# A change to a kernel

A Trainium2 kernel in raw Bass. Each change is traced through the code before it is run; then its result is given, and at the end why.

## The inputs

From the reference program:

~~~python
D_MODEL = 1024
BATCH = 1
SEQ = 256
DEPTH = 2
GRID_W = 64
HEAD_DIM = 128
ATTN_WIDTH = D_MODEL
N_HEADS = ATTN_WIDTH // HEAD_DIM
N_KV_HEADS = 2
GROUP = N_HEADS // N_KV_HEADS
KV_WIDTH = N_KV_HEADS * HEAD_DIM
Q_BLOCK = 128
ROPE_THETA = 10000.0
ROPE_HALF = HEAD_DIM // 2
POOL_WINDOWS = (2, 4, 8, 16)
N_POOL_GROUPS = 4
POOL_WIDTH = D_MODEL // 2
POOL_GROUP_DIM = POOL_WIDTH // N_POOL_GROUPS
IN_COLS = ATTN_WIDTH + 2 * KV_WIDTH + POOL_WIDTH + 2 * D_MODEL
N_PEER_HEADS = 8
PEER_QUERY_DIM = 512
SUBKEY_DIM = PEER_QUERY_DIM // 2
N_KEYS = 128
N_EXPERTS = N_KEYS * N_KEYS
PEER_TOPK = 16
TOKEN_BLOCK = 128
N_ADA = 6
EPS = 1e-6
CTX_LEN = 256
N_HEADS_2 = 16
HEAD_DIM_2 = D_MODEL // N_HEADS_2
D_FF = 2816
N_MIXERS = 2
NA_KH_MAX = 8
NA_KW = 16
NA_QC = 16
NA_KBW = 2 * NA_KW
CONV_W = 3
ROPE_BASE = 10000.0
N_MOD = 9
N_NA_LAYERS = (DEPTH + N_MIXERS - 1) // N_MIXERS
N_CONV_LAYERS = DEPTH // N_MIXERS
DN_ALPHA = (2.0 * DEPTH) ** 0.25
LN_EPS = 1e-6
def setup_inputs(seed=0):
    out = dict(first_inputs(seed))
    for name, value in second_inputs(seed + 1).items():
        if name != "x":
            out[name + "_2"] = value
    return out
def setup_inputs(seed=0):
    import zlib
    import numpy as np
    out = dict(_drawn_inputs(seed))
    spreads = {}
    factors = {'ada_b': 3.935,
     'norm_mix_w': 3.745,
     'q_norm_w': 8.0,
     'k_norm_w': 8.0,
     'pool_scale': 4.09,
     'norm_ffn_w': 2.795,
     'ctx_2': 200.0,
     'ada_b_2': 4.44,
     'na_rpb_2': 64.0,
     'c_ctx_2': 8.0}
    for name, (base, spread) in spreads.items():
        noise = np.random.default_rng([zlib.crc32(name.encode()), seed]).standard_normal(out[name].shape)
        drawn = base * np.exp(spread * noise) if base else spread * noise
        out[name] = jnp.asarray(drawn.astype(out[name].dtype))
    for name, factor in factors.items():
        out[name] = (out[name] * factor).astype(out[name].dtype)
    return out
~~~

## The kernel

This version passes the check below. Parts that the changes do not touch are left out, as marked.

~~~python
from collections import namedtuple
import numpy as np
import concourse.bass as bass
from concourse import mybir
from concourse.alu_op_type import AluOpType as ALU
F32 = mybir.dt.float32
F32R = mybir.dt.float32r
U32 = mybir.dt.uint32
ACT = mybir.ActivationFunctionType
AX = mybir.AxisListType
P = 128
D = 1024
KT = D // P
T = 256
TT = T // P
DEPTH = 2
GRID_W = 64
# ... lines 18 to 22 left out
PEER_HEADS, TOPK, KEYS = 8, 16, 128
LISTS = 2 * PEER_HEADS
QK_HEADS = HEADS + KV_HEADS
HEADS2, HEAD_DIM2 = 16, 64
FF_TILES = 22
ROWS = T // GRID_W
NA_KW = 16
RPB_H, RPB_W = 15, 31
ALPHA = (2.0 * DEPTH) ** 0.25
# ... lines 32 to 38 left out
UNIT = 1024
HALF = UNIT // 2
# ... lines 41 to 43 left out
    def put(stage, units, name, columns):
        assert len(units) == len(columns), (stage, len(units), len(columns))
        for k, column in zip(units, columns):
            out[stage, k] = (name, column)
# ... lines 48 to 72 left out
def plan():
# ... lines 74 to 76 left out
    def add(name, units, split, groups=0, source=None, skip=0):
# ... lines 78 to 87 left out
    for l in range(DEPTH):
# ... lines 89 to 96 left out
        add(f"expert_v.{l}", KEYS, True)
    add("ffn.0.0", 3 * FF_TILES, True, FF_TILES)
# ... lines 99 to 109 stand in the diff
    for name, units in (("fold1.0", 48), ("fold1.1", 48), ("fold2", 72 * DEPTH)):
        fold_at[name] = placed
# ... lines 112 to 127 left out
    place = {unit: q for q, unit in enumerate(order)}
# ... lines 129 to 144 left out
def operands_made():
# ... lines 146 to 151 left out
    out, n = {}, 0
    for name, tiles_ in order:
# ... lines 154 to 159 stand in the diff
        out[name] = (at, n)
        at += n
# ... lines 162 to 165 left out
    at, out = 0, {}
# ... lines 167 to 176 left out
class Seen:
    def __init__(self):
        self.at = {}
# ... lines 180 to 186 stand in the diff
    col_at, n_cols = column_places()
    tab_at, _ = table_places()
    def sb(name, shape, dt=F32):
        return ctx.enter_context(nc.sbuf_tensor(name, shape, dt))
    def sem(name):
        return ctx.enter_context(nc.semaphore(name))
    X = sb("X", [P, KT, T])
    XHL = sb("XHL", [P, KT, 2, T], F32R)
    XH, XL = XHL[:, :, 0, :], XHL[:, :, 1, :]
    raw = sb("raw", [P, 4, UNIT])
    wh = sb("wh", [P, 4, HALF], F32R)
    wl = sb("wl", [P, 4, HALF], F32R)
# ... lines 199 to 203 left out
    AH = nc.alloc_sbuf_tensor_at("AH", [P, 2, T], F32R, offset=side_at + 4 * 6 * T)
    AL = nc.alloc_sbuf_tensor_at("AL", [P, 2, T], F32R, offset=side_at + 4 * 8 * T)
# ... lines 206 to 214 left out
    arena = sb("arena", [P, T * KEYS])
# ... lines 216 to 218 left out
    ident = sb("ident", [P, P])
# ... lines 220 to 222 left out
    eps = sb("eps", [P, 1])
# ... lines 224 to 226 left out
        at = 72 * DEPTH if side else 72 * l
        return mod2[:, at + a:at + b]
    scale = sb("scale", [P, KT])
    coef = sb("coef", [P, 2, KT])
    view_coef = sb("view_coef", [P, 2, KT])
    routed = sb("routed", [P, 3, T])
# ... lines 233 to 238 stand in the diff
    def tiles(at, n, w=T):
        return arena[:, at:at + n * w].rearrange("p (n w) -> p n w", w=w)
    def spread(view, n):
        return view.unsqueeze(1).broadcast_to([P, n, view.shape[-1]])
    def column(name, k=0, n=1):
        at = col_at[name][0]
        return cols[:, at + k:at + k + n]
    gates = arena[:, :].rearrange("p (t j) -> p t j", j=KEYS)
    PROJ, SQ, QW, ROT, ROPED, RMS = 0, 8192, 10752, 13312, 15872, 18432
# ... lines 248 to 251 left out
    MODUL, ATTNO, MERGED = 12288, 8192, 14336
# ... lines 253 to 261 left out
    QT, KTL, KTC, TMP, VNAT = 16384, 18432, 22528, 26624, 28672
# ... lines 263 to 268 stand in the diff
    pool_pair = (in_arena("pool_h", [P, POOL_GROUPS, T], POOLX, F32R)[:, :, :],
# ... lines 270 to 281 left out
    c_experts = tiles(SUMS + D, 2, D // 2)
    unread_experts, unread_ffn = tiles(SUMS, 2, D // 2), tiles(QT, 2, D // 2)
# ... lines 284 to 289 stand in the diff
    halves_free = sem("halves_free")
    raw_used = sem("raw_used")
    group_free = sem("group_free")
# ... lines 293 to 296 left out
    stored = sem("stored")
# ... lines 298 to 309 left out
    stat_ready = sem("stat_ready")
    rms_ready = sem("rms_ready")
    m_ready = sem("m_ready")
    xh_ready = sem("xh_ready")
    xl_ready = sem("xl_ready")
    centred = sem("centred")
# ... lines 316 to 318 left out
    dve_step = sem("dve_step")
    act_step = sem("act_step")
    space_free = sem("space_free")
    x_done = sem("x_done")
# ... lines 323 to 360 left out
    evacuated = sem("evacuated")
# ... lines 362 to 365 left out
    view_ready = sem("view_ready")
    head_inverse = sem("head_inverse")
# ... lines 368 to 373 stand in the diff
    BATCHES = T // BATCH
    block = ctx.enter_context(nc.Block())
# ... lines 376 to 379 left out
    CTX_FROM = 103
    def ctx_tile_at(j, late):
        k, rest = divmod(j - late - CTX_FROM, 3)
# ... lines 383 to 385 left out
    def sum_closed(engine, st, half):
        engine.wait_ge(halves_free, SLOTS + 2 * (st.s + st.units - 1) + half + 1)
    @block.sync
    def _(sp):
        seen = Seen()
# ... lines 391 to 428 left out
        for st in stages.values():
# ... lines 430 to 444 left out
            if rounds > 0:
                per = 8 if st.split else 4
                with sp.Fori(0, rounds) as i:
                    for b in range(4):
                        q = st.q + 4 + b
                        s, v = released(q - 4)
                        sp.wait_ge(s, v + per * i)
# ... lines 452 to 454 left out
            for k in range(4 + 4 * max(rounds, 0), st.units):
# ... lines 456 to 465 stand in the diff
        pool.dma_start(cols[:, :], columns).then_inc(prepared, 16)
        pool.dma_start(ident[:, :], tables[:, tab_at["ident"][0]:tab_at["ident"][0] + P]).then_inc(prepared, 16)
        pool.dma_start(iota[:, :], tables[:, tab_at["iota"][0]:tab_at["iota"][0] + P]).then_inc(prepared, 16)
        pool.memset(mean_d[:, :], 1.0 / D).then_inc(constants_set, 1)
        pool.memset(eps[:, :], EPS).then_inc(constants_set, 1)
# ... lines 471 to 509 left out
        pool.dma_start(c_ffn, c_spill[0, :, :].rearrange("p (n w) -> p n w", w=D // 2)).then_inc(ffn_c_loaded, 16)
        pool.wait_ge(space_free, DEPTH)
        pool.dma_start(tiles(CTX, KT), ctx_in).then_inc(tables_loaded, 16)
        pool.dma_start(A(TAB2, 4 * T + P + GRID_W), tables[:, at2:at2 + 4 * T + P + GRID_W]).then_inc(tables_loaded, 16)
        for qb in range(TT):
            for r2 in range(2):
                row = 2 * qb + r2
                dst = arena[64 * r2:64 * r2 + 64, BIAS + qb * HEADS2 * T:BIAS + (qb + 1) * HEADS2 * T]
                pool.dma_start(dst.rearrange("p (h r) -> p h r", h=HEADS2),
# ... lines 519 to 531 stand in the diff
        steps = Steps()
        raws = {}
        def hi(st, k, i=0, per=0):
# ... lines 535 to 542 left out
        def group_done(st, k, i=0, per=0):
            act.wait_ge(halves_free, SLOTS + 2 * (st.s + k + 1) + 2 * per * i)
        def product(st, evacuate=None, a=0, b=None, then=None, opened=False, both=False):
# ... lines 546 to 551 left out
            def step(k, i, per):
                hi(st, k + 1, i, per)
                take(k, i, per)
# ... lines 555 to 578 left out
        def to_arena(at, func=ACT.Copy, scale=1.0):
            def evacuate(k, bank, released):
                act.activation(arena[:, bass.ds(at + k * T, T)], bank[:, 0:T], func, scale=scale)\
                   .then_inc(group_free, 1)
            return evacuate
        def pairs(st, nin, func, hooks=None, then=None, opened=False):
# ... lines 585 to 639 left out
        def operand(ks, source, shift=None, pair=first_pair):
            for k in ks:
                act.wait_ge(m_ready, seen("m_ready"))
                if shift is None:
                    act.activation(pair[0][:, k, :], source[:, k, :], ACT.Copy).then_inc(xh_ready, 1)
                else:
                    act.activation(pair[0][:, k, :], source[:, k, :], ACT.Identity, bias=shift(k)).then_inc(xh_ready, 1)
        def squares(view, sq, semaphore, name):
            for k in range(KT):
                if name is not None:
                    act.wait_ge(semaphore, seen(name))
                act.activation(A(sq + k * T, T), view[:, k, :], ACT.Square).then_inc(squares_ready, 1)
# ... lines 652 to 654 left out
        def take_table(func):
            act.activation(small[:, UNREAD:UNREAD + 1], eps[:, 0:1], func)
        def token_root(bank, func, dst, updates=0):
            if updates:
                act.wait_ge(view_ready, 1 + KT * updates)
            root(bank[:, 0:T], dst)
            take_table(func)
        def copy_sum(st):
            for half in range(2):
                sum_closed(act, st, half)
                act.activation(token_sums[:, 0, HALF * half:HALF * (half + 1)], banks[half][:, :],
                               ACT.Copy).then_inc(sum_copied[0], 1)
# ... lines 667 to 670 left out
        rms = A(RMS, T)
        modul = tiles(MODUL, KT)
# ... lines 673 to 805 left out
        ctx_tiles, modul, rms = tiles(CTX, KT), tiles(TMP, KT), A(RMS2, T)
        def shift_of(l, base, side):
            return lambda k: second_mod(l, base + k, base + k + 1, side)
        shift = lambda k: coef[:, 1, k:k + 1]
        def stream_root(bank, updates):
# ... lines 811 to 821 stand in the diff
            hooks[6 + n] = lambda n=n: operand((2 * n, 2 * n + 1), modul, shift_of(0, 0, 0), second_pair)
        pairs(stages["ffn.0.0"], 2, ACT.Silu, hooks, then=stages["ffn.0.0.x"], opened=True)
        def context_squares():
            seen("stat_ready")
            squares(ctx_tiles, ZSQ, centred, "centred")
        hooks = {-1: lambda: copy_sum(stages["ffn.0.0"]), 1: context_squares, 4: lambda: stream_root(banks[7][:, 0:T], 1)}
# ... lines 828 to 836 left out
        st = stages["kv_ctx"]
# ... lines 838 to 850 left out
        product(st, None, 15, 16, then=stages["qkv"])
        values(st, 2)
        st = stages["qkv"]
        product(st, to_arena(QT), 0, 16)
        product(st, None, 16, 24, then=stages["na_o"])
        values(st, 0)
        before = DEPTH * HEADS
# ... lines 858 to 871 left out
        for n in range(HEADS2):
            for i in range(2):
# ... lines 874 to 876 left out
                act.activation(A(PT2 + (n % 2) * 1024 + i * 512, 512), banks[2 + i][:, :],
                               ACT.Copy).then_inc(pt_copied, 1)
            if n + 2 < HEADS2:
                exps2(n + 2)
# ... lines 881 to 911 stand in the diff
        steps = Steps()
        tt_op = dve.tensor_tensor
        MUL, ADD, SUB = ALU.mult, ALU.add, ALU.subtract
        def step(ins):
            ins.then_inc(dve_step, steps.one())
        def settle():
            dve.wait_ge(dve_step, steps.n)
        def lo(st, k, i=0, per=0):
            s, q = st.s + k, place[st.name, k]
            for half in range(2):
                n = 2 * s + half
                dve.wait_ge(hi_ready, n + 1 + 2 * per * i)
                tt_op(wl[:, n % 4, :], raw[:, q % 4, HALF * half:HALF * (half + 1)], wh[:, n % 4, :].bitcast(F32),
                      SUB).then_inc(lo_ready, 1)
            if (st.name, k) in fold_after:
                fold(st.name, *fold_after[st.name, k])
# ... lines 928 to 946 left out
        def group_done(st, k, i=0, per=0):
            dve.wait_ge(halves_free, SLOTS + 2 * (st.s + k + 1) + 2 * per * i)
        def product(st, evacuate=None, a=0, b=None, then=None, opened=False):
# ... lines 950 to 981 left out
        def residual(factors):
            def evacuate(k, bank):
                dve.scalar_tensor_tensor(X[:, bass.ds(k, 1), :], bank[:, 0:T].unsqueeze(1), factors(k),
                                         X[:, bass.ds(k, 1), :], MUL, ADD).then_inc(group_free, 1)
            return evacuate
        def pairs(st, nin, combine, hooks=None, then=None, opened=False):
# ... lines 988 to 1054 left out
        def rest(ks, source, shift=None, pair=first_pair):
            for k in ks:
                dve.wait_ge(xh_ready, seen("xh_ready"))
                high = pair[0][:, k, :].bitcast(F32)
                if shift is None:
                    tt_op(pair[1][:, k, :], source[:, k, :], high, SUB).then_inc(xl_ready, 1)
                else:
                    dve.scalar_tensor_tensor(pair[1][:, k, :], source[:, k, :], shift(k), high, ADD,
                                             SUB).then_inc(xl_ready, 1)
        def scaled(ks, src, dst, factor, over=None):
# ... lines 1065 to 1070 left out
        def operand(src, dst, factor, shift, over=None, pair=first_pair):
            scaled((0, 1), src, dst, factor, over)
            for k in range(KT):
                rest((k,), dst, shift, pair)
                if k + 2 < KT:
                    scaled((k + 2,), src, dst, factor, over)
        def invert(rms):
            dve.wait_ge(rms_ready, seen("rms_ready"))
            step(dve.reciprocal(rms, rms))
            settle()
# ... lines 1081 to 1086 left out
        def add_bias(l, which, a, b, sides=1):
# ... lines 1088 to 1109 left out
        def modulation(l, base, n, side):
            return second_mod(l, base + 8 * n, base + 8 * (n + 1), side)
        def operand_coefficients(l, base, side, weight, bias=None):
# ... lines 1113 to 1125 left out
        X_ = X[:, :, :]
# ... lines 1127 to 1411 left out
            def gated(j, i=0, more=0):
                dve.wait_ge(h_loaded[j % 4], 16 * (KEYS // 4 * l + j // 4 + 1) + 16 * i)
                tt_op(AP_[:, j % 2, :].unsqueeze(2), HV[:, j % 4, :].unsqueeze(2),
                      gates[:, :, bass.ds(j + more, 1)], MUL).then_inc(gate_done, 1)
# ... lines 1416 to 1460 left out
        ctx_tiles, modul, rms = tiles(CTX, KT), tiles(TMP, KT), A(RMS2, T)
        factor, shift = (lambda k: coef[:, 0, k:k + 1]), (lambda k: coef[:, 1, k:k + 1])
        def stream_coefficients(weight, bias=None):
            step(dve.tensor_scalar(view_coef[:, 0, :], column(weight, 0, KT), ALPHA, None, MUL))
            if bias is None:
                dve.memset(view_coef[:, 1, :], 0.0).then_inc(view_coef_ready, 1)
            else:
                dve.tensor_scalar(view_coef[:, 1, :], column(bias, 0, KT), ALPHA, None, MUL)\
                    .then_inc(view_coef_ready, 1)
            settle()
# ... lines 1471 to 1476 stand in the diff
                tt_op(view[:, k, :], view[:, k, :], banks[6][:, 0:T], SUB).then_inc(centred, 1)
            seen("stat_ready")
        def update_view(ks):
            for k in ks:
                dve.scalar_tensor_tensor(X[:, k, :], X[:, k, :], view_coef[:, 0, k:k + 1], rms, MUL, MUL)\
                   .then_inc(view_step, 1)
        def ffn_combine(j, i, body, bank):
# ... lines 1484 to 1502 left out
        hooks = {-1: last_experts, 5: first_coefficients}
# ... lines 1504 to 1509 left out
        hooks[15] = context_gate
# ... lines 1511 to 1514 left out
        factor_of_sum = lambda k: scale[:, k:k + 1]
# ... lines 1516 to 1522 left out
        hooks = {-1: context_sum, 0: lambda: centre(ctx_tiles), 5: context_inverse, 6: context_normed}
# ... lines 1524 to 1533 left out
        st = stages["kv_ctx"]
        product(st, None, 0, 1)
        dve.wait_ge(view_ready, 1 + KT)
        stream_sum(stages["ffn.0.0.x"], factor_of_sum, X_, evacuated)
        product(st, None, 1, 3)
# ... lines 1539 to 1545 stand in the diff
            piece()
            product(st, None, n, n + 1, then=stages["qkv"])
        st = stages["qkv"]
# ... lines 1549 to 1567 left out
        before = DEPTH * HEADS
# ... lines 1569 to 1592 left out
        for n in range(HEADS2):
# ... lines 1594 to 1596 left out
                maxes2(n + 3)
# ... lines 1598 to 1645 stand in the diff
        def convolve(k):
            dve.wait_ge(group_free, 2 + st.g + 16 + k + 1)
# ... lines 1648 to 1655 left out
            tt_op(modul[:, k, :], conv[:, k, :], b_gate[:, k, :], MUL).then_inc(m_ready, 1)
# ... lines 1657 to 1676 stand in the diff
        acts = [0]
        pe.sem_inc(halves_free, SLOTS)
        pe.sem_inc(onehots_free, 2)
        pe.sem_inc(group_free, 2)
# ... lines 1681 to 1733 left out
        def product(st, a=0, b=None, pair=first_pair, opened=False, merged=False):
# ... lines 1735 to 1764 left out
        def outer(st, k, i, per, moving_h, moving_l, first, final):
            for half in range(2):
                n = 2 * (st.s + k) + half
                pe.wait_ge(lo_ready, n + 1 + 2 * per * i)
                for kk in range(4):
                    o = 4 * half + kk
# ... lines 1771 to 1777 stand in the diff
                for tt in range(TT):
                    out = banks[2 * tt + half][:, :]
                    high, low = AH[:, j, tt * P:(tt + 1) * P], AL[:, j, tt * P:(tt + 1) * P]
# ... lines 1781 to 1786 stand in the diff
                kt = k - (st.units - KT)
                for half in range(2):
                    n = 2 * (st.s + k) + half
                    pe.wait_ge(lo_ready, n + 1)
                    for tt in range(TT):
                        out, at = banks[2 * tt + half][:, :], slice(tt * P, (tt + 1) * P)
                        high, low = pair[0][:, kt, at], pair[1][:, kt, at]
# ... lines 1794 to 1797 left out
        def pairs(st, nin, hooks=None, pair=first_pair, before_acc=None, opened=False):
# ... lines 1799 to 1803 left out
            def first(j, i, body):
                g = st.g + j + 1
                pe.wait_ge(group_free, g + 1 + body * i)
                for c in range(nin):
# ... lines 1808 to 1810 left out
                    else:
# ... lines 1812 to 1818 stand in the diff
                    opening(st, [banks[4 + st.g % 2][:, c * T:(c + 1) * T] for c in range(2)], pair, True)
# ... lines 1820 to 1854 left out
        def column_mean(view, bank, semaphore, name):
            for k in range(KT):
                pe.wait_ge(semaphore, seen(name))
                last = pe.matmul(bank[:, 0:T], mean_d[:, :], view[:, k, :], start=k == 0, stop=k == KT - 1)
            last.then_inc(stat_ready, 1)
        def keep_busy(n, bank):
            for _ in range(n):
                pe.matmul(bank[:, 0:P], mean_d[:, :], mean_d[:, :], start=True, stop=True)
        def mean_square(sq, bank):
            column_mean(tiles(sq, KT), bank, squares_ready, "squares_ready")
# ... lines 1865 to 2028 left out
        ctx_tiles, X_ = tiles(CTX, KT), X[:, :, :]
# ... lines 2030 to 2035 left out
            column_mean(ctx_tiles, banks[6], evacuated, "evacuated")
# ... lines 2037 to 2039 left out
        st = stages["kv_ctx"]
# ... lines 2041 to 2051 left out
        st = stages["qkv"]
# ... lines 2053 to 2069 left out
        before = DEPTH * HEADS
# ... lines 2071 to 2113 left out
        for n in range(HEADS2):
            if n + 3 < HEADS2:
                scores2(n + 3)
# ... lines 2117 to 2143 stand in the diff
    def put(name, value):
        a, w = at[name]
        out[:, a:a + w] = value
# ... lines 2147 to 2153 left out
        half = d // (2 * quarter)
# ... lines 2155 to 2172 left out
    first = np.clip(qc - NA_KW // 2, 0, GRID_W - NA_KW)
# ... lines 2174 to 2176 left out
def tile_units(w):
    n = w.shape[1] // P
    return w.reshape(KT, P, n, P).transpose(2, 1, 0, 3).reshape(n, P, UNIT)
def column_units(w):
    return w.reshape(D, -1, P).transpose(1, 2, 0)
def fill_stream(i):
    stages, _, _, _, _, fold_at, placed = plan()
    stream = np.empty((placed, P, UNIT), np.float32)
    def put(name, units):
        at = stages[name].source
        stream[at:at + len(units)] = units
    for l in range(DEPTH):
# ... lines 2189 to 2199 left out
        for k in range(2):
# ... lines 2201 to 2203 left out
            first = np.where(f == 0, 0, 3 * f - 1)
# ... lines 2205 to 2208 left out
    for l in range(DEPTH):
        stream[fold_at[f"fold1.{l}"]:fold_at[f"fold1.{l}"] + 48] = column_units(i["ada_w"][l])
        stream[fold_at["fold2"] + 72 * l:fold_at["fold2"] + 72 * (l + 1)] = column_units(i["ada_w_2"][l])
# ... lines 2212 to 2220 stand in the diff
    out = np.empty((P, n), np.float32)
    def put(name, v):
        a, w = at[name]
        out[:, a:a + w] = np.asarray(v).reshape(w, P).T
# ... lines 2225 to 2247 left out
def kernel(**inputs):
# ... lines 2249 to 2252 left out
    arrays = {
# ... lines 2254 to 2267 stand in the diff
~~~

## The check

Each version is built for the chip and then run in the instruction-level simulator with its race detector on. The run must end, and the outputs must be finite and agree with the reference within bounds. A version can fail by a data race, a semaphore race, a deadlock, NaN or inf, wrong values, a read of memory that it has not written, or a refusal by the build. The simulator fills memory that was never written with NaN and refuses most reads of bytes that still belong to an earlier tile.

## Change 1, to the kernel above

~~~diff
--- before.py
+++ after.py
@@ -99,11 +99,11 @@
     add("ffn.0.0.x", 3 * FF_TILES, True, FF_TILES, source="ffn.0.0")
     add("kv_ctx", 16, True, 8, source="qkv_matrix", skip=8)
     add("qkv", 24, True, 16, source="qkv_matrix")
-    add("na_o", KT, True, KT)
+    add("na_o", KT, True)
     add("ffn.0.1", 3 * FF_TILES, True, FF_TILES)
     add("ffn.1.0", 3 * FF_TILES, True, FF_TILES)
     add("conv_in", 24, True, 24)
-    add("conv_o", KT, True, KT)
+    add("conv_o", KT, True)
     add("ffn.1.1", 3 * FF_TILES, True, FF_TILES)
     folds = folds_after()
     fold_at = {}
@@ -154,6 +154,8 @@
         n += tiles_
         out[name] = n
     return out
+BOUNDARIES = ("na_o", "ffn.0.1", "ffn.1.0", "conv_o", "ffn.1.1")
+NORM_OF = {"na_o": (0, 1), "ffn.0.1": (0, 2), "ffn.1.0": (1, 0), "conv_o": (1, 1), "ffn.1.1": (1, 2)}
 def column_places():
     at, out = 0, {}
     for name, n in COLUMNS:
@@ -180,7 +182,7 @@
     def __call__(self, name, k=1):
         self.at[name] = self.at.get(name, 0) + k
         return self.at[name]
-def build(nc, ctx, stream, columns, tables, x_in, ctx_in, rpb, c_rows, h_spill, c_spill, out):
+def build(nc, ctx, stream, columns, tables, x_in, ctx_in, rpb, c_rows, norm_rows, h_spill, c_spill, gate_spill, out):
     stages, order, place, spans, folded_units, fold_at, _ = plan()
     fold_after = folds_after()
     made = operands_made()
@@ -233,6 +235,14 @@
     c_kept = sb("c_kept", [P, 2, D // 2])
     small = sb("small", [P, 64])
     UNREAD = 62
+    XT = X[:, :, :].rearrange("p k t -> p (k t)").rearrange("p (n w) -> p n w", w=D)
+    CHUNKS = [(tt, half) for half in range(2) for tt in range(TT)]
+    def tokens_of(c):
+        tt, half = CHUNKS[c]
+        return XT[:, tt, HALF * half:HALF * (half + 1)]
+    def stat(at, n=1):
+        return small[:, at:at + n]
+    TOTAL, LOCAL, SPREAD, APART, BETWEEN, MEAN, VARIANCE, DEVIATION, INVERSE, OFFSET = (0, 4, 8, 12, 14, 16, 18, 20, 22, 24)
     banks = [ctx.enter_context(nc.psum_tensor(f"bank{i}", [P, 512], F32)) for i in range(8)]
     def A(at, n):
         return arena[:, at:at + n]
@@ -263,6 +273,9 @@
     ZSQ = VNAT
     PR2, PT2 = 10240, 12288
     CONV, CU, CT = 16384, 2048, 4352
+    GATE_ROW, GATE_SPREAD = 0, 1024
+    NORM_ROWS = (22528, 24576, 28672, 30720, 6400)
+    GATED, SQUARED = 12288, 14336
     X2HL = in_arena("X2HL", [P, KT, 2, T], X2, F32R)
     first_pair = (XH, XL, XHL[:, :, :, :].rearrange("p k two t -> p k (two t)"))
     second_pair = (X2HL[:, :, 0, :], X2HL[:, :, 1, :], X2HL[:, :, :, :].rearrange("p k two t -> p k (two t)"))
@@ -284,6 +297,13 @@
     token_sums = tiles(SUMS, TT, D)
     def turned_sum(o):
         return banks[(0, 2, 1, 3)[o // 2]][:, (o % 2) * T:(o % 2 + 1) * T]
+    def turned_tile(n, o):
+        return banks[((0, 2, 1, 3), (0, 2, 1, 3), (0, 1, 6, 7), (0, 2, 1, 3))[n][o // 2]][:, (o % 2) * T:(o % 2 + 1) * T]
+    def gate_row(half):
+        return arena[:, GATE_ROW + HALF * half:GATE_ROW + HALF * (half + 1)]
+    def norm_row(n, which, half):
+        at = NORM_ROWS[n] + D * which + HALF * half
+        return arena[:, at:at + HALF]
     raw_ready = [sem(f"raw_ready{i}") for i in range(4)]
     hi_ready = sem("hi_ready")
     lo_ready = sem("lo_ready")
@@ -368,6 +388,25 @@
     turned_used = sem("turned_used")
     inverse_spread = sem("inverse_spread")
     view_coef_ready = sem("view_coef_ready")
+    gate_column = sem("gate_column")
+    gate_spilled = sem("gate_spilled")
+    gate_loaded = sem("gate_loaded")
+    gate_ready = sem("gate_ready")
+    norms_loaded = sem("norms_loaded")
+    base_step = sem("base_step")
+    base_ready = sem("base_ready")
+    base_turned = sem("base_turned")
+    first_tokens = sem("first_tokens")
+    local_mean = sem("local_mean")
+    spread_ready = sem("spread_ready")
+    variance_ready = sem("variance_ready")
+    deviation_ready = sem("deviation_ready")
+    inverse_ready = sem("inverse_ready")
+    normed_first = sem("normed_first")
+    normed_second = sem("normed_second")
+    tile_turned = sem("tile_turned")
+    moved_ready = sem("moved_ready")
+    out_ready = sem("out_ready")
     OPENED = 2
     PAIR_BANKS, SWAP_BANKS = (4, 0), (0, 1, 2, 3, 6, 7, 6, 7)
     SLOTS = 4
@@ -456,10 +495,10 @@
                 q = st.q + k
                 sp.wait_ge(*released(q - 4))
                 sp.dma_start(raw[:, q % 4, :], stream[st.source + k, :, :]).then_inc(raw_ready[q % 4], 16)
-        for k in range(0, KT, 2):
-            sp.wait_ge(x_done, KT * DEPTH + k + 2)
-            sp.dma_start(out[:, k:k + 2, :], X[:, k:k + 2, :]).then_inc(stored, 16)
-        sp.wait_ge(stored, 16 * KT // 2)
+        for c, (tt, half) in enumerate(CHUNKS):
+            sp.wait_ge(out_ready, c + 1)
+            sp.dma_start(out[:, tt, HALF * half:HALF * (half + 1)], tokens_of(c)).then_inc(stored, 16)
+        sp.wait_ge(stored, 16 * len(CHUNKS))
     @block.gpsimd
     def _(pool):
         pool.dma_start(X[:, :, :], x_in).then_inc(x_loaded, 16)
@@ -519,13 +558,37 @@
                                rpb[:, :, (7 - row) * GRID_W:(7 - row + ROWS) * GRID_W]).then_inc(bias_loaded, 16)
         pool.wait_ge(tables_loaded, 64)
         pool.tensor_scalar(tiles(CTX, KT), tiles(CTX, KT), ALPHA, None, ALU.mult).then_inc(view_ready, 1)
-        for n, name in enumerate(("ffn.0.0.x", "qkv", "ffn.0.1", "ffn.1.0", "conv_in", "ffn.1.1")):
+        for n, name in enumerate(("ffn.0.0.x", "qkv")):
             pool.wait_ge(xl_ready, made[name])
             pool.wait_ge(view_coef_ready, n + 1)
             for k in range(KT):
                 pool.wait_ge(view_step, KT * n + k + 1)
                 pool.tensor_scalar(X[:, k, :], X[:, k, :], view_coef[:, 1, k:k + 1], None, ALU.add)\
                     .then_inc(view_ready, 1)
+        def load_gate(n):
+            pool.wait_ge(gate_column, n + 1)
+            pool.dma_start(gate_spill[n, :].rearrange("(p k) -> p k", k=KT), scale[:, :]).then_inc(gate_spilled, 16)
+            pool.wait_ge(gate_spilled, 16 * (n + 1))
+            pool.dma_start(A(GATE_SPREAD, D), gate_spill[n:n + 1, :].broadcast_to([P, D])).then_inc(gate_loaded, 16)
+            pool.wait_ge(gate_loaded, 16 * (n + 1))
+            pool.tensor_copy(A(GATE_ROW, D).rearrange("p (k w) -> p k w", w=P),
+                             A(GATE_SPREAD, D).rearrange("p (w k) -> p k w", k=KT)).then_inc(gate_ready, 1)
+        def load_norm(n):
+            for which in range(2):
+                pool.dma_start(A(NORM_ROWS[n] + D * which, D), norm_rows[2 * n + which:2 * n + which + 1, :]
+                               .broadcast_to([P, D])).then_inc(norms_loaded, 16)
+        load_gate(0)
+        for n, name in enumerate(("ffn.0.1", "ffn.1.0", "conv_in", "ffn.1.1")):
+            pool.wait_ge(xl_ready, made[name])
+            load_norm(n)
+            pool.wait_ge(norms_loaded, 32 * (n + 1))
+            for tt in range(TT):
+                pool.tensor_tensor(XT[:, tt, :], XT[:, tt, :], A(NORM_ROWS[n], D), ALU.mult).then_inc(base_step, 1)
+            for tt in range(TT):
+                pool.wait_ge(base_step, TT * n + tt + 1)
+                pool.tensor_tensor(XT[:, tt, :], XT[:, tt, :], A(NORM_ROWS[n] + D, D), ALU.add).then_inc(base_ready, 1)
+            load_gate(n + 1)
+        load_norm(4)
     @block.scalar
     def _(act):
         seen = Seen()
@@ -811,11 +874,26 @@
             if updates:
                 act.wait_ge(view_ready, 1 + KT * updates)
             root(bank, rms)
-        def layer_norm(updates, func=ACT.Silu):
-            seen("stat_ready")
-            take_table(ACT.Sqrt)
-            squares(X, ZSQ, centred, "centred")
-            token_root(banks[7], func, rms, updates)
+        def token_statistics(n):
+            for c in range(len(CHUNKS)):
+                act.wait_ge(local_mean, len(CHUNKS) * n + c + 1)
+                act.activation(A(SQUARED + HALF * c, HALF), tokens_of(c), ACT.Square, bias=stat(LOCAL + c),
+                               accum_out=stat(SPREAD + c)).then_inc(spread_ready, 1)
+            act.wait_ge(variance_ready, n + 1)
+            act.activation(stat(DEVIATION, TT), stat(VARIANCE, TT), ACT.Sqrt, bias=eps[:, 0:1],
+                           scale=1.0 / D).then_inc(deviation_ready, 1)
+        def boundary(n, func=ACT.Silu):
+            token_statistics(n)
+            act.wait_ge(inverse_ready, n + 1)
+            for half in range(2):
+                part = XT[:, 0, HALF * half:HALF * (half + 1)]
+                act.activation(part, part, ACT.Identity, bias=stat(OFFSET), scale=stat(INVERSE)).then_inc(normed_first, 1)
+            for k in range(KT):
+                act.wait_ge(tile_turned, KT * n + k + 1)
+                act.activation(XH[:, k, :], turned_tile(n, k), ACT.Identity, bias=coef[:, 1, k:k + 1],
+                               scale=coef[:, 0, k:k + 1]).then_inc(xh_ready, 1)
+            if func is not None:
+                take_table(func)
         hooks = {-1: lambda: copy_sum(stages[f"expert_v.{DEPTH - 1}"]), 0: lambda: squares(X, ZSQ, x_done, "x_done"),
                  4: lambda: stream_root(banks[6][:, 0:T], 0)}
         for n in range(4):
@@ -881,31 +959,28 @@
             if n % 2 == 0 and n:
                 head_pair_out(n // 2 - 1)
         head_pair_out(KT - 1)
+        take_table(ACT.Sqrt)
         product(stages["na_o"], then=stages["ffn.0.1"], both=True)
-        layer_norm(2)
-        operand(range(KT), modul, shift)
+        boundary(0)
         pairs(stages["ffn.0.1"], 2, ACT.Silu, then=stages["ffn.1.0"], opened=True)
-        copy_sum(stages["ffn.0.1"])
+        take_table(ACT.Sqrt)
         hi(stages["ffn.1.0"], 1)
-        layer_norm(3)
-        operand(range(KT), modul, shift)
+        boundary(1)
         pairs(stages["ffn.1.0"], 2, ACT.Silu, then=stages["conv_in"], opened=True)
-        copy_sum(stages["ffn.1.0"])
+        take_table(ACT.Sqrt)
         hi(stages["conv_in"], 1)
-        layer_norm(4)
-        operand(range(KT), modul, shift)
-        product(stages["conv_in"], to_arena(CONV), then=stages["conv_o"], opened=True)
-        operand(range(KT), modul)
-        product(stages["conv_o"], then=stages["ffn.1.1"], both=True)
-        layer_norm(5)
-        operand(range(KT), modul, shift)
+        boundary(2, None)
+        st = stages["conv_o"]
+        product(stages["conv_in"], to_arena(CONV), then=st, opened=True)
+        operand((0, 1), modul)
+        for k in range(2, KT):
+            product(st, None, k - 2, k - 1)
+            operand((k,), modul)
+        product(st, None, KT - 2, KT, then=stages["ffn.1.1"], both=True)
+        boundary(3)
         pairs(stages["ffn.1.1"], 2, ACT.Silu, opened=True)
-        copy_sum(stages["ffn.1.1"])
-        layer_norm(6)
-        for k in range(KT):
-            act.wait_ge(centred, seen("centred"))
-            act.activation(X[:, k, :], X[:, k, :], ACT.Identity, bias=column("ln_b.1.2", k),
-                           scale=column("ln_g.1.2", k)).then_inc(x_done, 1)
+        take_table(ACT.Sqrt)
+        token_statistics(4)
     @block.vector
     def _(dve):
         seen = Seen()
@@ -1471,6 +1546,10 @@
         def residual_factor(l, base, side, res):
             step(dve.tensor_scalar(scale[:, :], modulation(l, base, 2, side), res, None, MUL))
             settle()
+        def gate_factor(l, base, res, n):
+            if n:
+                dve.wait_ge(gate_ready, n)
+            dve.tensor_scalar(scale[:, :], modulation(l, base, 2, 0), res, None, MUL).then_inc(gate_column, 1)
         def centre(view, tile_wise=True):
             dve.wait_ge(stat_ready, seen("stat_ready"))
             for k in range(KT):
@@ -1539,7 +1618,10 @@
         operand_coefficients(0, 24, 0, "ln_g.0.0", "ln_b.0.0")
         stream_coefficients("ln_g.0.0", "ln_b.0.0")
         centre(X_)
-        product(st, None, 3, 9)
+        product(st, None, 3, 8)
+        add_bias(0, 2, 40, 48)
+        gate_factor(0, 24, 1.0, 0)
+        product(st, None, 8, 9)
         invert(rms)
         product(st, None, 9, 11)
         for n, piece in pieces(11, X_, rms, shift, second_pair).items():
@@ -1598,48 +1680,111 @@
             if n % 2 == 0 and n:
                 rest_of_head(n // 2 - 1)
         rest_of_head(KT - 1)
-        dve.wait_ge(view_ready, 1 + 2 * KT)
-        add_bias(0, 2, 40, 48)
         add_bias(0, 2, 48, 72)
-        residual_factor(0, 24, 0, 1.0)
         def coefficients(l, which, next_l, next_base):
-            name = (f"ln_g.{l}.{which}", f"ln_b.{l}.{which}")
-            operand_coefficients(next_l, next_base, 0, *name)
-            stream_coefficients(*name)
-        def layer_norm(then):
-            centre(X_)
-            lo(then, 1)
-            invert(rms)
-            operand(X_, modul, factor, shift, rms)
-        def ffn(name, l, which, updates, then, after=None):
+            operand_coefficients(next_l, next_base, 0, f"ln_g.{l}.{which}", f"ln_b.{l}.{which}")
+        def lo_half(st, k, half):
+            n, q = 2 * (st.s + k) + half, place[st.name, k]
+            dve.wait_ge(hi_ready, n + 1)
+            tt_op(wl[:, n % 4, :], raw[:, q % 4, HALF * half:HALF * (half + 1)], wh[:, n % 4, :].bitcast(F32),
+                  SUB).then_inc(lo_ready, 1)
+        def token_sums_closed(st, n):
+            base_scale = ALPHA if n else 1.0
+            at = {}
+            def gated(c):
+                tt, half = CHUNKS[c]
+                if tt == 0:
+                    dve.wait_ge(first_tokens, 2 * n + half + 1)
+                else:
+                    sum_closed(dve, st, half)
+                step(tt_op(A(GATED + HALF * c, HALF), banks[2 * tt + half][:, :], gate_row(half), MUL))
+                at["gated", c] = steps.n
+            def added(c):
+                tt, half = CHUNKS[c]
+                base = tokens_of(c) if n else banks[4 + 2 * tt + half][:, :]
+                dve.wait_ge(dve_step, at["gated", c])
+                step(dve.scalar_tensor_tensor(tokens_of(c), base, base_scale, A(GATED + HALF * c, HALF), MUL, ADD,
+                                              accum_out=stat(TOTAL + c)))
+                at["added", c] = steps.n
+            def mean(c):
+                dve.wait_ge(dve_step, at["added", c])
+                dve.tensor_scalar(stat(LOCAL + c), stat(TOTAL + c), -1.0 / HALF, None, MUL).then_inc(local_mean, 1)
+            dve.wait_ge(gate_ready, n + 1)
+            if n:
+                dve.wait_ge(base_ready, TT * n)
+            gated(0)
+            gated(1)
+            if n == 0:
+                dve.wait_ge(base_turned, 1)
+            added(0)
+            gated(2)
+            added(1)
+            mean(0)
+            gated(3)
+            added(2)
+            mean(1)
+            added(3)
+            mean(2)
+            mean(3)
+            dve.wait_ge(local_mean, len(CHUNKS) * (n + 1))
+            step(tt_op(stat(APART, TT), stat(LOCAL, TT), stat(LOCAL + TT, TT), SUB))
+            step(tt_op(stat(MEAN, TT), stat(LOCAL, TT), stat(LOCAL + TT, TT), ADD))
+            settle()
+            step(dve.scalar_tensor_tensor(stat(BETWEEN, TT), stat(APART, TT), HALF / 2.0, stat(APART, TT), MUL, MUL))
+            step(dve.tensor_scalar(stat(MEAN, TT), stat(MEAN, TT), 0.5, None, MUL))
+            settle()
+            dve.wait_ge(spread_ready, len(CHUNKS) * n + 2)
+            step(tt_op(stat(BETWEEN, TT), stat(BETWEEN, TT), stat(SPREAD, TT), ADD))
+        def variance(n):
+            dve.wait_ge(spread_ready, len(CHUNKS) * (n + 1))
+            settle()
+            tt_op(stat(VARIANCE, TT), stat(BETWEEN, TT), stat(SPREAD + TT, TT), ADD).then_inc(variance_ready, 1)
+        def inverse(n):
+            dve.wait_ge(deviation_ready, n + 1)
+            step(dve.reciprocal(stat(INVERSE, TT), stat(DEVIATION, TT)))
+            settle()
+        def boundary(st, n, then):
+            token_sums_closed(st, n)
+            lo_half(then, 1, 0)
+            variance(n)
+            lo_half(then, 1, 1)
+            inverse(n)
+            tt_op(stat(OFFSET, 1), stat(MEAN, 1), stat(INVERSE, 1), MUL).then_inc(inverse_ready, 1)
+            for half in range(2):
+                part = XT[:, 1, HALF * half:HALF * (half + 1)]
+                dve.tensor_scalar(part, part, stat(MEAN + 1), stat(INVERSE + 1), ADD, MUL).then_inc(normed_second, 1)
+            if (then.name, 1) in fold_after:
+                fold(then.name, *fold_after[then.name, 1])
+            def moved(k):
+                dve.wait_ge(tile_turned, KT * n + k + 1)
+                dve.tensor_scalar(modul[:, k, :], turned_tile(n, k), coef[:, 0, k:k + 1], coef[:, 1, k:k + 1], MUL,
+                                  ADD).then_inc(moved_ready, 1)
+            moved(0)
+            for k in range(KT):
+                if k + 1 < KT:
+                    moved(k + 1)
+                dve.wait_ge(moved_ready, KT * n + k + 1)
+                rest((k,), modul)
+        def ffn(name, l, which, n, then, after=None):
             def coefficients_after():
                 if name == "ffn.1.1":
                     add_bias(1, 2, 64, 72)
-                residual_factor(l, 0 if which == 0 else 48, 0, 0.5)
+                gate_factor(l, 0 if which == 0 else 48, 0.5, n)
                 if after is not None:
-                    dve.wait_ge(view_ready, 1 + KT * updates)
                     add_bias(1, 2, *((0, 24) if after == (1, 0) else (24, 40)))
                     coefficients(l, which, *after)
-            hooks = {n + 1: lambda n=n: update_view((2 * n, 2 * n + 1)) for n in range(4)}
-            hooks[8] = coefficients_after
-            pairs(stages[name], 2, ffn_combine, hooks, then=then, opened=True)
-            dve.wait_ge(view_ready, 1 + KT * updates)
-            stream_sum(stages[name], factor_of_sum, X_, evacuated)
+            pairs(stages[name], 2, ffn_combine, {8: coefficients_after}, then=then, opened=True)
         coefficients(0, 1, 0, 48)
-        product(stages["na_o"], residual(lambda k: scale[:, bass.ds(k, 1)]), then=stages["ffn.0.1"])
-        layer_norm(stages["ffn.0.1"])
-        ffn("ffn.0.1", 0, 2, 3, stages["ffn.1.0"], (1, 0))
-        layer_norm(stages["ffn.1.0"])
-        ffn("ffn.1.0", 1, 0, 4, stages["conv_in"], (1, 24))
-        layer_norm(stages["conv_in"])
+        product(stages["na_o"], None, then=stages["ffn.0.1"])
+        boundary(stages["na_o"], 0, stages["ffn.0.1"])
+        ffn("ffn.0.1", 0, 2, 1, stages["ffn.1.0"], (1, 0))
+        boundary(stages["ffn.0.1"], 1, stages["ffn.1.0"])
+        ffn("ffn.1.0", 1, 0, 2, stages["conv_in"], (1, 24))
+        boundary(stages["ffn.1.0"], 2, stages["conv_in"])
         st = stages["conv_in"]
         cu, conv = tiles(CU, KT, T + 2), tiles(CT, KT)
         b_gate, c_gate, hv = tiles(CONV, KT), tiles(CONV + 8 * T, KT), tiles(CONV + 16 * T, KT)
-        product(st, None, 0, 3, opened=True)
-        for k in range(KT):
-            update_view((k,))
-            product(st, None, 3 + k, 4 + k)
-        product(st, None, 11, 12)
+        product(st, None, 0, 12, opened=True)
         step(dve.memset(A(CU, KT * (T + 2)), 0.0))
         settle()
         product(st, None, 12, 17)
@@ -1657,20 +1802,43 @@
         for k in range(KT - 1):
             product(st, None, 17 + k, 18 + k, then=stages["conv_o"])
             convolve(k)
-        rest((0, 1, 2, 3, 4, 5), modul)
+        co = stages["conv_o"]
+        rest((0, 1), modul)
+        product(co, None, 0, 1)
         convolve(KT - 1)
-        rest((6, 7), modul)
-        dve.wait_ge(view_ready, 1 + 5 * KT)
+        rest((2,), modul)
+        for k in range(3, KT):
+            product(co, None, k - 2, k - 1)
+            rest((k,), modul)
         add_bias(1, 2, 40, 64)
-        residual_factor(1, 24, 0, 1.0)
+        gate_factor(1, 24, 1.0, 3)
         coefficients(1, 1, 1, 48)
-        product(stages["conv_o"], residual(lambda k: scale[:, bass.ds(k, 1)]), then=stages["ffn.1.1"])
-        layer_norm(stages["ffn.1.1"])
-        ffn("ffn.1.1", 1, 2, 6, None)
-        centre(X_)
-        invert(rms)
-        for k in range(KT):
-            tt_op(X[:, k, :], X[:, k, :], rms, MUL).then_inc(centred, 1)
+        product(co, None, KT - 2, KT, then=stages["ffn.1.1"])
+        boundary(co, 3, stages["ffn.1.1"])
+        ffn("ffn.1.1", 1, 2, 4, None)
+        token_sums_closed(stages["ffn.1.1"], 4)
+        def weighted_out(c):
+            dve.wait_ge(dve_step, centre_known)
+            tt, half = CHUNKS[c]
+            step(dve.scalar_tensor_tensor(A(GATED + HALF * c, HALF), tokens_of(c), stat(MEAN + tt), norm_row(4, 0, half),
+                                          ADD, MUL))
+            return steps.n
+        def finished(c, weighted_at):
+            dve.wait_ge(dve_step, weighted_at)
+            tt, half = CHUNKS[c]
+            dve.scalar_tensor_tensor(tokens_of(c), A(GATED + HALF * c, HALF), stat(INVERSE + tt), norm_row(4, 1, half), MUL,
+                                     ADD).then_inc(out_ready, 1)
+        dve.wait_ge(norms_loaded, 32 * 5)
+        centre_known = steps.n
+        begun = [weighted_out(0)]
+        variance(4)
+        begun += [weighted_out(1), weighted_out(2)]
+        inverse(4)
+        finished(0, begun[0])
+        finished(1, begun[1])
+        begun.append(weighted_out(3))
+        finished(2, begun[2])
+        finished(3, begun[3])
     @block.tensor
     def _(pe):
         seen = Seen()
@@ -1771,7 +1939,7 @@
                     last = three(banks[o // 2][:, (o % 2) * T:(o % 2 + 1) * T], n, P * kk, P * (kk + 1), moving_h,
                                  moving_l, first and o % 2 == 0, final and o % 2 == 1, True)
                 last.then_inc(halves_free, 1)
-        def token_rows(st, k, i, per, j, first, final):
+        def token_rows(st, k, i, per, j, first, final, by_tokens=False):
             for half in range(2):
                 n = 2 * (st.s + k) + half
                 pe.wait_ge(lo_ready, n + 1 + 2 * per * i)
@@ -1781,6 +1949,8 @@
                     pe.matmul(out, high, wh[:, n % 4, :], start=first, stop=False)
                     pe.matmul(out, high, wl[:, n % 4, :], start=False, stop=False)
                     last = pe.matmul(out, low, wh[:, n % 4, :], start=False, stop=final)
+                    if final and by_tokens and tt == 0:
+                        last.then_inc(first_tokens, 1)
                 last.then_inc(halves_free, 1)
         def value_rows(st, a, b, pair):
             for k in range(a, b):
@@ -1812,7 +1982,8 @@
                         tile(st, k, i, body * per, banks[4 + g % 2][:, c * T:(c + 1) * T], pair)
             def last(j, i, body, start=False, final=False):
                 pe.wait_ge(act_ready, acts[0] + j + 1 + body * i)
-                token_rows(st, min(nin + j * per + nin, count * per - 1), i, body * per, j % 2, start, final)
+                token_rows(st, min(nin + j * per + nin, count * per - 1), i, body * per, j % 2, start, final,
+                           st.name in BOUNDARIES)
             if opened:
                 pe.wait_ge(group_free, st.g + 1)
                 if summed_from:
@@ -2117,27 +2288,55 @@
             if n + 1 < HEADS2:
                 turn_probs2(n + 1)
             values2(n)
-        product(stages["na_o"])
-        def stream_norm(semaphore, name):
-            column_mean(X_, banks[6], semaphore, name)
-            mean_square(ZSQ, banks[7])
-            keep_busy(14, banks[0])
-        seen.at["group_free"] = 2 + stages["na_o"].g
-        stream_norm(group_free, "group_free")
+        def projection_rows(st, a, b):
+            for k in range(a, b):
+                pe.wait_ge(xl_ready, made[st.name] - KT + k + 1)
+                for half in range(2):
+                    n = 2 * (st.s + k) + half
+                    pe.wait_ge(lo_ready, n + 1)
+                    for tt in range(TT):
+                        out, at = banks[2 * tt + half][:, :], slice(tt * P, (tt + 1) * P)
+                        high, low = XH[:, k, at], XL[:, k, at]
+                        pe.matmul(out, high, wh[:, n % 4, :], start=k == 0, stop=False)
+                        pe.matmul(out, high, wl[:, n % 4, :], start=False, stop=False)
+                        last = pe.matmul(out, low, wh[:, n % 4, :], start=False, stop=k == KT - 1)
+                        if k == KT - 1 and tt == 0:
+                            last.then_inc(first_tokens, 1)
+                    last.then_inc(halves_free, 1)
+        def boundary(n):
+            pe.wait_ge(local_mean, len(CHUNKS) * n + 1)
+            keep_busy(18, banks[4])
+            for half in range(2):
+                pe.wait_ge(normed_first, 2 * n + half + 1)
+                pe.wait_ge(normed_second, 2 * n + half + 1)
+                for o in range(4 * half, 4 * half + 4):
+                    for tt in range(TT):
+                        last = pe.transpose(turned_tile(n, o)[:, tt * P:(tt + 1) * P], XT[:, tt, o * P:(o + 1) * P],
+                                            ident[:, :])
+                    last.then_inc(tile_turned, 1)
+        projection_rows(stages["na_o"], 0, KT - 1)
+        pe.wait_ge(view_ready, 1 + 2 * KT)
+        pe.wait_ge(xl_ready, made["na_o"])
+        for tt in range(TT):
+            for o in range(KT):
+                last = pe.transpose(banks[4 + 2 * tt + o // 4][:, (o % 4) * P:(o % 4 + 1) * P],
+                                    X[:, o, tt * P:(tt + 1) * P], ident[:, :])
+        last.then_inc(base_turned, 1)
+        projection_rows(stages["na_o"], KT - 1, KT)
+        boundary(0)
         pairs(stages["ffn.0.1"], 2, opened=True)
-        turn_sum()
-        stream_norm(evacuated, "evacuated")
+        keep_busy(8, banks[4])
+        boundary(1)
         pairs(stages["ffn.1.0"], 2, opened=True)
-        turn_sum()
-        stream_norm(evacuated, "evacuated")
+        keep_busy(8, banks[4])
+        boundary(2)
         product(stages["conv_in"], opened=True)
-        keep_busy(10, banks[0])
-        product(stages["conv_o"])
-        seen.at["group_free"] = 2 + stages["conv_o"].g
-        stream_norm(group_free, "group_free")
+        pe.wait_ge(group_free, 2 + stages["conv_in"].g + 2)
+        keep_busy(4, banks[0])
+        projection_rows(stages["conv_o"], 0, KT)
+        keep_busy(8, banks[4])
+        boundary(3)
         pairs(stages["ffn.1.1"], 2, opened=True)
-        turn_sum()
-        stream_norm(evacuated, "evacuated")
 def shape_tables():
     at, n = table_places()
     out = np.zeros((P, n), np.float32)
@@ -2212,9 +2411,9 @@
     put("qkv", tile_units(i["na_w_qkv_2"][0]))
     at = stages["qkv"].source + 2 * KT
     stream[at:at + KT] = i["na_w_qkv_2"][0][:, 2 * D:].reshape(KT, P, UNIT)
-    put("na_o", tile_units(i["na_w_out_2"][0]))
+    put("na_o", i["na_w_out_2"][0].reshape(KT, P, UNIT))
     put("conv_in", tile_units(i["sc_w_in_2"][0]))
-    put("conv_o", tile_units(i["sc_w_out_2"][0]))
+    put("conv_o", i["sc_w_out_2"][0].reshape(KT, P, UNIT))
     return stream
 def fill_columns(i):
     at, n = column_places()
@@ -2254,14 +2453,16 @@
         "stream": fill_stream(i), "columns": fill_columns(i), "tables": shape_tables(),
         "x_t": transposed_tokens(i["x"]), "ctx_t": transposed_tokens(i["ctx_2"]), "rpb": skewed_bias(i["na_rpb_2"][0]),
         "c_rows": np.stack([np.tile(i[name].reshape(1, D), (P, 1)) for name in ("c", "c_2", "c_ctx_2")]),
+        "norm_rows": np.stack([i[name][NORM_OF[at]] for at in BOUNDARIES for name in ("ln_g_2", "ln_b_2")]),
     }
     nc = bacc.Bacc("TRN2", target_bir_lowering=False, num_devices=1)
     args = [nc.dram_tensor(name, a.shape, F32, kind="ExternalInput").ap() for name, a in arrays.items()]
-    out = nc.dram_tensor("out_t", (P, KT, T), F32, kind="ExternalOutput").ap()
+    out = nc.dram_tensor("out_t", (P, TT, D), F32, kind="ExternalOutput").ap()
     h_spill = nc.dram_tensor("h_spill", (KEYS, P, T), F32, kind="Internal").ap()
     c_spill = nc.dram_tensor("c_spill", (2, P, D), F32, kind="Internal").ap()
+    gate_spill = nc.dram_tensor("gate_spill", (len(BOUNDARIES), D), F32, kind="Internal").ap()
     with ExitStack() as ctx:
-        build(nc, ctx, *args, h_spill, c_spill, out)
+        build(nc, ctx, *args, h_spill, c_spill, gate_spill, out)
     r = run_bass_kernel_spmd(nc, [arrays], core_ids=[0])
     y = r.results[0]["out_t"]
-    return np.ascontiguousarray(y.transpose(1, 0, 2).reshape(D, T).T)[None]
+    return np.ascontiguousarray(y.transpose(1, 0, 2).reshape(T, D))[None]
~~~

### Trace

1. Hunks in order.
- `na_o`, `conv_o` lose their groups.
- New `BOUNDARIES`, `NORM_OF`; new `build` arguments.
- `XT` aliases `X` by tokens; `CHUNKS`, `stat` slots 0..25 of `small`.
- New arena offsets: gate row 0, gate spread 1024, norm rows, `GATED`, `SQUARED`.
- `turned_tile`, `gate_row`, `norm_row`; 19 new semaphores.
- SP stores four chunks.
- Pool: view updates cut to two, then `load_gate`, `load_norm` and base updates.
- ACT: `token_statistics`, `boundary`, conv_o interleaved with its operand.
- DVE: `gate_factor`, `token_sums_closed`, `variance`, `inverse`, `moved`, final output.
- PE: `first_tokens`, `projection_rows`, transposes, `keep_busy`.
- Host: weight rows, `norm_rows`, `gate_spill`, output layout.

2. Gate row layout. `gate_spill[n, :].rearrange("(p k) -> p k")` puts `scale[p,k]` at p*8+k. The read `"p (w k) -> p k w"` puts element w*8+k at k*128+w. Feature k*128+w receives `scale[w,k]`, which is correct. The load waits `gate_spilled` 16(n+1) and the copy waits `gate_loaded`, so neither DRAM nor the spread is read early. The Trainium skill's DMA page demands that completion wait, and it is there.

3. Reuse of `scale` and the gate row. `gate_factor` calls use n = 0,1,2,3,4, so `gate_column` reaches 5, and Pool waits for 1..5. For n=1 DVE waits `gate_ready` 1, so load 0 has read `scale`. The copy into the gate row for n+1 follows `gate_column` n+2, which DVE raises after boundary n read the row. Closed.

4. Is `mod2` 40..48 complete at unit 8 of kv_ctx, where `add_bias(0, 2, 40, 48)` now stands? The fold schedule is left out. The add-then-scale sequence itself is the old one. It stays open.

5. Does arena 0..2048 belong to something alive at `load_gate(0)`? CTX, BIAS and TAB2 offsets are left out. Load 0 follows `xl_ready` of qkv. If this is the context region (8*256 = 2048 columns), its readers are done, but the printed lines do not decide.

6. Norm rows. Row 2n+which matches `norm_rows`. Ranges are 22528, 24576, 28672, 30720 and 6400, each 2048 wide. TMP is 26624..28672, conv output 16384..22528, CU 2048..4112, CT 4352..6400. None overlap, and 30720+2048 = 32768 is the arena's end. `norms_loaded` waits are 32(n+1); the last, 160, precedes `weighted_out`.

7. Base for n=0. Pool raises `view_ready` to 1+16 = 17; PE waits `1 + 2 * KT`, then transposes all of X into banks 4..7. Chunk (tt, half) reads bank 4+2tt+half. DVE waits `base_turned` before overwriting the alias. X already carries ALPHA from the view coefficients, so the scale is 1.0. For n>=1, Pool's multiply and add run after `xl_ready` of the stage, hence after every transpose, and DVE waits `base_ready` 2n with ALPHA. Pool raises 2 per boundary. It agrees.

8. `keep_busy(18, banks[4])` after `local_mean` 4n+1: bank 4 is read only by chunk 0, and `mean(0)` waits its `added` step. Chunks 1, 2, 3 use banks 6, 5, 7. No overlap there.

9. Sums. `first_tokens` rises twice per boundary stage, once per half on tt=0; DVE waits 2n+half+1. Chunks 1 and 3 use `sum_closed`. In `projection_rows` accumulation starts with k==0 on whole banks and ends with k==7, so no flags are mixed.

10. Statistics. LOCAL holds minus the chunk mean; ACT squares x+LOCAL. Between-term: 512*512/1024 = 256 = HALF/2. MEAN is minus the mean. Variance waits `spread_ready` 4(n+1), the root uses scale 1/D and eps. OFFSET = MEAN*INVERSE for tt=0, and `(x+MEAN)*INVERSE` for tt=1. Both right. RAW hazards on DVE have `settle` or explicit waits, and the VectorE page names a semaphore as a cure for a [P,1] statistic.

11. In-place normalisation: DVE overwrites tt=1 after all four squares; ACT overwrites tt=0 after its wait for `inverse_ready`, which DVE raises after waiting for all four squares. PE waits `normed_first` and `normed_second` 2n+half+1. The transposes for tile o read both tt, then raise `tile_turned`.

12. Bank sharing among engines. Once tile 0 is turned, ACT and DVE both read bank 0, and PE may write tile 1 into its other 256 columns. The PSUM page calls any two engines on one bank and quadrant a collision. Bytes are disjoint or both are reads, so no byte-level race exists. Whether the detector counts this as a conflict depends on its rule; the old `turned_sum` had the same two-per-bank layout, but its waits are left out. This remains the main doubt.

13. conv_o slots. ACT: operand 0,1, then product 0 / operand 2 up to product 5 / operand 7, then units 6 and 7. DVE: rest 0,1, unit 0, convolve 7, rest 2, then units 1..5 with rest 3..7, then 6 and 7. `hi(2)` needs PE unit 0, which of the operand tiles needs only XL 0. Progress holds.

14. PE `projection_rows` has no group wait, and `2 + g + 2` is already passed by product. Could conv_in's last bank still be read? XL 0 follows ACT's XH 0, which ACT issues after its 24th evacuation. The skill states ScalarE is strict FIFO, so the evacuation precedes it.

15. Operand reuse: `operand` overwrites XH[0] after ACT evacuated group 23, so PE has finished reading it. `coef` is rewritten only in hook 8, after `rest` saw every `xh_ready`.

16. Output. `weighted_out` uses MEAN after `centre_known`; `finished` waits its own weighted step and follows `inverse(4)`. `out_ready` 1..4 matches SP. Output [P, TT, D] is transposed to tokens, correctly. Weight rows `reshape(KT, P, UNIT)` match a contraction over tile k.

17. Weighing: every traced count closes. Open are the shared-bank reads (B), the arena region at 0 (B or F) and the early bias add (F). The riskiest new access is the overwrite of X through `XT` at boundary 0, closed by `dve.wait_ge(base_turned, 1)`. The forecast is a pass.

Verdict before the run: it passes the check (chance of passing: 68 in 100).

### Result

The version failed with a data race.

~~~text
PsumBankConflict: PSUM bank conflict (core 0): DVE READ(bank0) and the earlier PE WRITE(bank0) both use PSUM bank 0, partitions 0-31, and nothing orders them: the earlier instruction is PE instruction #17642 and engine DVE is only synchronized with PE instructions through #17640.
Prior Instruction I-35054 :  PE Matmult out=[dt.float32@bank0_set+384:[[512, 128], [1, 128]]] in=[dt.float32@ident_set:[[128, 128], [1, 128]], dt.float32@X_set+1152:[[2048, 128], [1, 128]]] start_tensor_calc=True stop_tensor_calc=True is_transpose=True tile_size=(128, 128) tile_position=(0, 0)  update:S[tile_turned]++1
Current Instruction I-17924 : DVE TensorScalarPtr wait:S[tile_turned]>=1 out=[dt.float32@arena_set+26624:[[32768, 128], [1, 256]]] in=[dt.float32@bank0_set:[[512, 128], [1, 256]], dt.float32@coef_set:[[16, 128], [1, 1]], dt.float32@coef_set+8:[[16, 128], [1, 1]]] op0=AluOpType.mult reverse0=False op1=AluOpType.add reverse1=False apply_transpose=False is_tensor_scalar_addr=False is_scalar_tensor_tensor=False is_tensor_tensor_scan=False negate_second_output=False  update:S[moved_ready]++1
~~~

## Trying a fix

Step 12 found it: DVE's `moved(0)`, released by `tile_turned` 1, reads bank 0 while PE #17642, the `tt` 1 transpose of tile 1, writes it at +384. Both readers must wait for the bank's second tile; DVE must also follow ACT's reads there, counted by `xh_ready`.

~~~diff
--- before.py
+++ after.py
@@ -890,5 +890,5 @@
                 act.activation(part, part, ACT.Identity, bias=stat(OFFSET), scale=stat(INVERSE)).then_inc(normed_first, 1)
             for k in range(KT):
-                act.wait_ge(tile_turned, KT * n + k + 1)
+                act.wait_ge(tile_turned, KT * n + k // 2 * 2 + 2)
                 act.activation(XH[:, k, :], turned_tile(n, k), ACT.Identity, bias=coef[:, 1, k:k + 1],
                                scale=coef[:, 0, k:k + 1]).then_inc(xh_ready, 1)
@@ -1756,6 +1756,8 @@
             if (then.name, 1) in fold_after:
                 fold(then.name, *fold_after[then.name, 1])
+            highs = seen.at["xh_ready"]
             def moved(k):
-                dve.wait_ge(tile_turned, KT * n + k + 1)
+                dve.wait_ge(tile_turned, KT * n + k // 2 * 2 + 2)
+                dve.wait_ge(xh_ready, highs + k // 2 * 2 + 2)
                 dve.tensor_scalar(modul[:, k, :], turned_tile(n, k), coef[:, 0, k:k + 1], coef[:, 1, k:k + 1], MUL,
                                   ADD).then_inc(moved_ready, 1)
~~~

PE finishes both tiles of a bank before ACT reads it, and DVE reads only after ACT's two copies. The last waits are 8(n+1) and `highs` + 8, both reached: ACT's eight copies need nothing from DVE once `inverse_ready` has risen. No space is added. The risk is a second fault hidden behind this one, in the arena region at 0, the early `add_bias`, or bank reuse by `projection_rows`, where the deciding lines are left out. Chance of passing: 69 in 100.

The patched version passed the check.

The run shows that the added waits together clear the reported conflict; the patched version was not run on a chip. It cures the fault, and gives up overlap of ACT and DVE within a bank. No run tested the `xh_ready` wait alone; it also makes DVE's own `tile_turned` wait redundant. "need nothing from DVE once `inverse_ready` has risen" is false: PE's transposes still wait for DVE's `normed_second`.

## Why change 1 failed

The deciding rule is bank by quadrant, not bytes. It is in the message and in the Trainium skill's PSUM page. Before the change the boundary's operand did not come from PSUM: ACT and DVE both made it from `modul`, in SBUF.

A run on a chip can go wrong too. The PSUM page measured error 1004 and wrong reads for such pairs, disjoint columns and two readers included. This kernel's timing on a chip was not run.

The trace in hindsight. Step 12 had the place and let it go: "Whether the detector counts this as a conflict depends on its rule". It treated disjoint bytes and read-read access as a partial defence. The PSUM page excludes both, and the result counts a PE write beside a DVE read as a data race; no run reported two readers. The increment stands inside the loop over o, and no PE wait lies between the four tiles of one half, which could be read from the printed lines. The appeal to the old `turned_sum` closed nothing, since its waits were not seen.

Step 15 is also false in part. `coef` is likely not rewritten only in hook 8: `coefficients(0, 1, 0, 48)` and `coefficients(1, 1, 1, 48)` call `operand_coefficients` outside the hooks. Both come before their boundary's use and after `rest` saw every `xh_ready` of the earlier operand, and the patched version passed with them. Step 1 also miscounts the `stat` slots: `OFFSET` takes one column, at 24, so they are 0..24, which is harmless.

The doubts left open in steps 4 and 5 concern lines that the patched version keeps. It passed the check with them, which settles nothing about a chip.

To carry over. When tiles packed two to a PSUM bank are released by a semaphore one at a time, check that each of the producer's writes to that bank and quadrant, to whichever tile, is ordered before or after each read. Check also that something orders the accesses of two reading engines to the same bank and quadrant, whatever counts release them.
